# A change to a kernel

A Trainium2 kernel in Tile. Each change is traced through the code before it is run; then its result is given, and at the end why.

## The inputs

From the reference program:

~~~python
D_MODEL = 2048
BATCH = 1
SEQ = 512
DEPTH = 2
GRID_W = 64
CTX_LEN = 256
N_MIXERS = 2
N_LRU = (DEPTH + 1) // 2
N_ATT = DEPTH // 2
LRU_WIDTH = D_MODEL
LRU_BLOCKS = 16
LRU_BLOCK = LRU_WIDTH // LRU_BLOCKS
LRU_C = 8.0
CONV_W = 4
CONV_PAD = (2, 1)
ATT_HEAD_DIM = 64
ATT_HEADS = D_MODEL // (2 * ATT_HEAD_DIM)
ATT_V_DIM = 2 * ATT_HEAD_DIM
ATT_WIDTH = ATT_HEADS * ATT_V_DIM
ROPE_FREQS = ATT_HEAD_DIM // 4
ROPE_BASE = 10000.0
Q_BLOCK = 128
EPS = 1e-6
kernel_name = "hybrid_rglru_diffattn_dit_block"
_drawn_inputs = setup_inputs
def setup_inputs(seed: int = 0) -> dict:
    key = jax.random.key(seed)
    ks = jax.random.split(key, 24)
    f32 = jnp.float32
    D, W = D_MODEL, LRU_WIDTH
    u = jax.random.uniform(ks[11], (N_LRU, 2, W), f32, 0.9, 0.999)
    a = u ** (1.0 / LRU_C)
    return {
        "x": jax.random.normal(ks[0], (BATCH, SEQ, D), f32),
        "c": jax.random.normal(ks[1], (BATCH, D), f32),
        "ctx": jax.random.normal(ks[2], (BATCH, CTX_LEN, D), f32),
        "c_ctx": jax.random.normal(ks[3], (D,), f32),
        "mod_w": jax.random.normal(ks[4], (DEPTH, D, 3 * D), f32) * (0.5 * D ** -0.5),
        "mod_b": jax.random.normal(ks[5], (DEPTH, 3 * D), f32) * 0.01,
        "norm_g": 1.0 + 0.1 * jax.random.normal(ks[6], (DEPTH, D), f32),
        "lru_w_in": jax.random.normal(ks[7], (N_LRU, D, 2 * W), f32) * D ** -0.5,
        "lru_conv_w": jax.random.normal(ks[8], (N_LRU, CONV_W, W), f32) * CONV_W ** -0.5,
        "lru_conv_b": jax.random.normal(ks[9], (N_LRU, W), f32) * 0.01,
        "lru_gate_w": jax.random.normal(ks[10], (N_LRU, 2, 2, LRU_BLOCKS, LRU_BLOCK, LRU_BLOCK), f32) * LRU_BLOCK ** -0.5,
        "lru_gate_b": jax.random.normal(ks[12], (N_LRU, 2, 2, LRU_BLOCKS, LRU_BLOCK), f32) * 0.01,
        "lru_lambda": jnp.log(a) - jnp.log1p(-a),
        "lru_w_out": jax.random.normal(ks[13], (N_LRU, W, D), f32) * W ** -0.5,
        "att_w_in": jax.random.normal(ks[14], (N_ATT, D, 4 * ATT_WIDTH), f32) * D ** -0.5,
        "att_q_norm": 1.0 + 0.1 * jax.random.normal(ks[15], (N_ATT, ATT_HEAD_DIM), f32),
        "att_k_norm": 1.0 + 0.1 * jax.random.normal(ks[16], (N_ATT, ATT_HEAD_DIM), f32),
        "att_lambda": 0.1 * jax.random.normal(ks[17], (N_ATT, 4, ATT_HEAD_DIM), f32),
        "att_subln": 1.0 + 0.1 * jax.random.normal(ks[18], (N_ATT, ATT_V_DIM), f32),
        "att_w_out": jax.random.normal(ks[19], (N_ATT, ATT_WIDTH, D), f32) * ATT_WIDTH ** -0.5,
    }
def setup_inputs(seed=0):
    import zlib
    import numpy as np
    out = dict(_drawn_inputs(seed))
    spreads = {}
    factors = {'lru_conv_b': 3.042,
     'lru_gate_b': 8.0,
     'att_q_norm': 8.0,
     'att_k_norm': 8.0,
     'att_lambda': 8.0,
     'att_subln': 5.645}
    for name, (base, spread) in spreads.items():
        noise = np.random.default_rng([zlib.crc32(name.encode()), seed]).standard_normal(out[name].shape)
        drawn = base * np.exp(spread * noise) if base else spread * noise
        out[name] = __import__('jax').numpy.asarray(drawn.astype(out[name].dtype))
    for name, factor in factors.items():
        out[name] = (out[name] * factor).astype(out[name].dtype)
    return out
~~~

## The kernel

This version passes the check below. Parts that the changes do not touch are left out, as marked.

~~~python
import math
from contextlib import ExitStack
import numpy as np
import concourse.bass as bass
import concourse.tile as tile
from concourse import mybir
F32 = mybir.dt.float32
F32R = mybir.dt.float32r
I32 = mybir.dt.int32
AF = mybir.ActivationFunctionType
ALU = mybir.AluOpType
AX = mybir.AxisListType.X
PSUM = bass.MemoryType.PSUM
DRAM = bass.MemoryType.DRAM
D = 2048
SEQ, CTX = 512, 256
T = SEQ + CTX
KT = D // 128
NTOK = T // 128
NB = 16
HEADS = 16
HD = 64
GRID_W = 64
EPS = 1e-6
UL = SEQ + 4 + CTX
LAM_INIT = 0.8 - 0.6 * math.exp(-0.3)
class Kern:
    def __init__(self, ctx, tc, a):
        self.ctx, self.tc, self.nc, self.a = ctx, tc, tc.nc, a
        self.wn, self.wx = 0, None
    def split(self, raw, hi, lo, hi_eng, lo_eng):
        nc = self.nc
        if hi_eng is nc.scalar:
            nc.scalar.copy(hi, raw)
        else:
            hi_eng.tensor_copy(hi, raw)
        lo_eng.tensor_tensor(lo, raw, hi.bitcast(F32), op=ALU.subtract)
    def weights(self, src, shape, hi_eng=None, lo_eng=None):
        nc, wp = self.nc, self.wp
        raw = wp.tile([128, 1024], F32, tag="raw", bufs=2, name="wraw")
        nc.sync.dma_start(raw, src)
        self.wn += 1
        if self.wx is not None and self.wn % 6 == 0:
            h = self.wx.tile([128, 1024], F32R, tag="whx", name="wh")
            l = self.wx.tile([128, 1024], F32R, tag="wlx", name="wl")
        else:
            h = wp.tile([128, 1024], F32R, tag="wh", bufs=5, name="wh")
            l = wp.tile([128, 1024], F32R, tag="wl", bufs=5, name="wl")
        self.split(raw, h, l, hi_eng or nc.vector, lo_eng or nc.gpsimd)
        f = lambda t: t.rearrange("p (k c) -> p k c", k=shape[0])
        return f(h), f(l)
    def psum(self, name="ps"):
        return self.pp.tile([128, 512], F32, tag=self.pstag[0], bufs=self.pstag[1], name=name)
    def rsqrt(self, pool, v, n, pre, bufs=1):
        nc = self.nc
        tl = lambda k, dt=F32: pool.tile([128, n], dt, tag=pre + k, name=pre + k, bufs=bufs)
        y, t, i, w = tl("y"), tl("t"), tl("i", I32), tl("w")
        nc.vector.tensor_scalar(i, v.bitcast(I32), 1, None, op0=ALU.arith_shift_right)
        nc.vector.tensor_scalar(y.bitcast(I32), i, -1.0, float(0x5F3759DF), op0=ALU.mult, op1=ALU.add)
        nc.vector.tensor_scalar(w, v, -0.5, None, op0=ALU.mult)
        for _ in range(3):
            nc.vector.tensor_tensor(t, y, y, op=ALU.mult)
            nc.vector.tensor_tensor(t, t, w, op=ALU.mult)
            nc.vector.scalar_tensor_tensor(y, t, 1.5, y, op0=ALU.add, op1=ALU.mult)
        return y
    def mod_chunk(self, layer, ch, pool, bufs):
        nc = self.nc
        for _ in self.mod_units(layer, ch, pool, bufs):
            pass
        return self.part
    def mod_units(self, layer, ch, pool, bufs):
        nc = self.nc
        ps = self.psum("mps")
        for u in range(4):
            w = pool.tile([128, 4, 256], F32, tag="mw", bufs=bufs, name="mw")
            nc.sync.dma_start(w, self.a["mod_w"][layer, ch, u])
            for j in range(4):
                nc.tensor.matmul(ps[32 * j:32 * j + 32, :256], self.scT[:, 4 * u + j, :], w[:, j, :],
                                 start=(u == 0), stop=(u == 3), tile_position=(0, 32 * j))
            if u < 3:
                yield
        part = pool.tile([128, 256], F32, tag="mpart", bufs=2, name="mpart")
        nc.scalar.copy(part, ps[:, :256])
        self.part = part
        yield
    def mod_stream(self, pool):
        for ch in range(16):
            yield from self.mod_units(1, ch, pool, 2)
            self.mod_cols(1, self.part, ch)
    def mod_cols(self, layer, part, ch):
        nc = self.nc
        ps = self.psum("mcol")
        for s in range(2):
            nc.tensor.matmul(ps[:, 2 * s:2 * s + 2], part[:, 128 * s:128 * s + 128], self.sel, start=True, stop=True)
        for s in range(2):
            c = 2 * ch + s
            kt = c % 16
            b = self.mb[:, layer, c:c + 1]
            if c < 16:
                nc.vector.tensor_scalar(self.AB[layer][kt][:, 2:4], ps[:, 2 * s:2 * s + 2], b, None, op0=ALU.add)
            else:
                t = self.cp.tile([128, 2], F32, tag="mt", bufs=2, name="mt")
                nc.vector.tensor_scalar(t, ps[:, 2 * s:2 * s + 2], b, 1.0, op0=ALU.add, op1=ALU.add)
                nc.vector.tensor_scalar(self.AB[layer][kt][:, 0:2], t, self.ng[:, layer, kt:kt + 1], None, op0=ALU.mult)
    def run(self):
        ctx, tc, nc, a = self.ctx, self.tc, self.nc, self.a
        self.cp = cp = ctx.enter_context(tc.tile_pool(name="cp", bufs=1))
        self.wp = ctx.enter_context(tc.tile_pool(name="wp", bufs=1))
        self.ctx3 = ctx.enter_context(ExitStack())
        self.hp = self.ctx3.enter_context(tc.tile_pool(name="hp", bufs=1))
        self.dp = ctx.enter_context(tc.tile_pool(name="dp", bufs=1, space=DRAM))
        self.consts()
        with tc.tile_pool(name="pp", bufs=1, space=PSUM) as self.pp:
            self.pstag = ("ps", 8)
            early = self.prologue()
            self.phase1(early)
            rest, done = self.phase2()
        self.phase3(rest, done)
        self.phase4()
    def cload(self, name, shape, src=None, eng=None):
        t = self.cp.tile(shape, F32, tag=name, name=name)
        (eng or self.nc.scalar).dma_start(t, self.a[name] if src is None else src)
        return t
    def consts(self):
        nc, cp, a = self.nc, self.cp, self.a
        cT = self.cload("cT", [128, 16, 2])
        self.ident = self.cload("ident", [128, 128])
        self.sel = self.cload("sel", [128, 2])
        self.selb = self.cload("selb", [128, 2, 128])
        self.mb = self.cload("mod_bT", [128, 2, 32])
        self.ng = self.cload("norm_gT", [128, 2, 16])
        self.scT = cp.tile([128, 16, 32], F32, tag="scT", name="scT")
        nc.gpsimd.memset(self.scT, 0.0)
        th = cp.tile([128, 16, 2], F32, tag="cth", name="cth")
        nc.scalar.activation(th, cT, AF.Tanh, scale=0.5)
        nc.vector.tensor_scalar(th, th, 0.5, 0.5, op0=ALU.mult, op1=ALU.add)
        nc.vector.tensor_tensor(self.scT[:, :, 0:2], th, cT, op=ALU.mult)
        self.AB = [[cp.tile([128, 4], F32, tag=f"ab{l}_{k}", name=f"ab{l}_{k}") for k in range(16)] for l in range(2)]
        self.convw = self.cload("conv_wT", [128, 16, 4])
        self.convb = self.cload("conv_bT", [128, 16])
        self.gb = self.cload("gate_bT", [128, 16, 4])
        self.lam = self.cload("lambdaT", [128, 32])
    def htiles(self, kt):
        return [self.htile(kt, g) for g in range(2)]
    def htile(self, kt, g):
        return self.hp.tile([128, 2, 384], F32R, tag=f"h{kt}{g}", name=f"h{kt}{g}")
    def h_evac(self, layer, kt, g, ps, h, pool):
        nc = self.nc
        ab = self.AB[layer][kt]
        t = pool.tile([128, 512], F32, tag="tmp", bufs=2, name="het")[:, :384]
        for (c0, c1, m) in (((0, 384, 0),) if g == 0 else ((0, 128, 0), (128, 384, 1))):
            nc.scalar.activation(t[:, c0:c1], ps[:, c0:c1], AF.Identity,
                                 scale=ab[:, m:m + 1], bias=ab[:, 2 + m:3 + m])
        self.split(t, h[:, 0, :], h[:, 1, :], nc.vector, nc.gpsimd if g else nc.vector)
    def norm_group(self, layer, g, kts, xt, pool):
        nc = self.nc
        for kt in kts:
            ps = self.psum("tps")
            for i in range(3):
                nc.tensor.transpose(ps[:, 128 * i:128 * i + 128], xt[3 * g + i][:, 128 * kt:128 * kt + 128], self.ident)
            self.h[kt][g] = self.htile(kt, g)
            self.h_evac(layer, kt, g, ps, self.h[kt][g], pool)
    def prologue(self):
        nc, tc, a = self.nc, self.tc, self.a
        early = {}
        with tc.tile_pool(name="pro", bufs=1) as pool:
            xt = []
            ss = self.cp.tile([128, 2, NTOK], F32, tag="ss0", name="ss0")
            for i in range(NTOK):
                t = pool.tile([128, D], F32, tag=f"x{i}", name=f"x{i}")
                nc.sync.dma_start(t, a["x"][128 * i:128 * i + 128] if i < 4 else a["ctx"][128 * (i - 4):128 * (i - 3)])
                xt.append(t)
                for f in range(2):
                    junk = self.wp.tile([128, 1024], F32, tag="raw", bufs=2, name="junk")
                    nc.scalar.activation(junk, t[:, 1024 * f:1024 * f + 1024], AF.Square,
                                         accum_out=ss[:, f, i:i + 1])
            v = self.cp.tile([128, NTOK], F32, tag="v0", name="v0")
# ... lines 178 to 180 left out
            for i in range(NTOK):
                nc.vector.tensor_scalar(xt[i], xt[i], r[:, i:i + 1], None, op0=ALU.mult)
            self.h = [[None, None] for _ in range(KT)]
            wu = {}
            def mods(j):
                for ch in (2 * j, 2 * j + 1, 8 + 2 * j, 9 + 2 * j):
                    yield from self.mod_units(0, ch, pool, 4)
                    self.mod_cols(0, self.part, ch)
# ... lines 189 to 209 left out
    def proj_mm(self, ps, w, wk, kt):
        nc = self.nc
        wh, wl = w[0][:, wk, :], w[1][:, wk, :]
        h = self.h[kt]
        first, last = kt == 0, kt == KT - 1
        for g in range(2):
            nc.tensor.matmul(ps[g][:, :384], wh, h[g][:, 0, :], start=first, stop=False)
        for g in range(2):
            nc.tensor.matmul(ps[g][:, :384], wh, h[g][:, 1, :], start=False, stop=False)
        for g in range(2):
            nc.tensor.matmul(ps[g][:, :384], wl, h[g][:, 0, :], start=False, stop=last)
    def proj(self, s):
        ps = [self.psum("proj") for _ in range(2)]
        for u in range(2):
            w = self.weights(self.a["w_in"][s, u], (8, 128))
            for k in range(8):
                self.proj_mm(ps, w, k, 8 * u + k)
            self.slots += 64 / 56
            while self.slots >= 1:
                next(self.stream, None)
                self.slots -= 1
        return ps
    def phase1(self, early):
# ... lines 233 to 235 left out
        t = {k: cp.tile([128, 32], F32, tag="sp" + k, name="sp" + k) for k in "abcd"}
# ... lines 237 to 250 left out
        sp = [cp.tile([128, 32], F32, tag=f"sp{i}", name=f"sp{i}") for i in range(2)]
        nc.vector.tensor_scalar(sp[0], t["d"], 8.0, None, op0=ALU.mult)
        nc.vector.tensor_scalar(sp[1], t["d"], -8.0, None, op0=ALU.mult)
        gbh = cp.tile([128, 16, 4], F32, tag="gbh", name="gbh")
        nc.vector.tensor_scalar(gbh, self.gb, 0.5, None, op0=ALU.mult)
        self.yd = [self.dp.tile([128, 2, T], F32, tag=f"yd{b}", name=f"yd{b}") for b in range(NB)]
        with tc.tile_pool(name="p1", bufs=1) as pool:
            up = [pool.tile([128, UL + 4], F32, tag=f"up{i}", name=f"up{i}") for i in range(2)]
# ... lines 259 to 269 left out
            for _ in self.stream:
                pass
    def lru_block(self, b, u, go, pool, sp, gbh):
        nc, a = self.nc, self.a
        cw = self.convw
        tl = lambda tag, bufs, n=UL, dt=F32: pool.tile([128, n], dt, tag=tag, bufs=bufs, name=tag)
        xc = tl("xc", 2)
        nc.gpsimd.tensor_scalar(xc, u[:, 2:2 + UL], cw[:, b, 2:3], self.convb[:, b:b + 1], op0=ALU.mult, op1=ALU.add)
        for k in (0, 1, 3):
            nc.vector.scalar_tensor_tensor(xc, u[:, k:k + UL], cw[:, b, k:k + 1], xc, op0=ALU.mult, op1=ALU.add)
        xh, xl = tl("xh", 1, dt=F32R), tl("xl", 1, dt=F32R)
        self.split(xc, xh, xl, nc.vector, nc.vector)
        if b % 2 == 0:
            raw = self.wp.tile([128, 1024], F32, tag="raw", bufs=2, name="graw")
            nc.sync.dma_start(raw, a["gate_w"][b // 2])
            self.gates = tl("gh", 1, 1024, F32R), tl("gl", 1, 1024, F32R)
            self.split(raw, *self.gates, nc.vector, nc.gpsimd)
        gh, gl = (t[:, 512 * (b % 2):512 * (b % 2) + 512] for t in self.gates)
        H2 = UL // 2
        r = [tl(f"r{d}", 1) for d in range(2)]
        ig = [tl(f"i{d}", 1) for d in range(2)]
        for q in range(4):
            d, kind = q // 2, q % 2
            wh, wl = gh[:, 128 * q:128 * q + 128], gl[:, 128 * q:128 * q + 128]
            for s in range(2):
                c = slice(H2 * s, H2 * s + H2)
                ps = self.psum("gps")
                nc.tensor.matmul(ps[:, :H2], wh, xh[:, c], start=True, stop=False)
                nc.tensor.matmul(ps[:, :H2], wh, xl[:, c], start=False, stop=False)
                nc.tensor.matmul(ps[:, :H2], wl, xh[:, c], start=False, stop=True)
                if kind == 0:
                    nc.scalar.activation(r[d][:, c], ps[:, :H2], AF.Sigmoid, bias=self.gb[:, b, q:q + 1])
                else:
                    nc.scalar.activation(ig[d][:, c], ps[:, :H2], AF.Tanh, bias=gbh[:, b, q:q + 1], scale=0.5)
        sg = tl("sg", 1, T)
        for g in range(2):
            nc.scalar.activation(sg[:, 384 * g:384 * g + 384], go[g][:, :384], AF.Tanh, scale=0.5)
        for g in range(2):
            c = slice(384 * g, 384 * g + 384)
            nc.vector.scalar_tensor_tensor(sg[:, c], sg[:, c], 1.0, go[g][:, :384], op0=ALU.add, op1=ALU.mult)
        hs = []
        for d in range(2):
# ... lines 312 to 323 left out
            if d == 0:
                nc.vector.tensor_tensor_scan(h[:, SEQ:T], at[:, C0:C0 + CTX], uu[:, C0:C0 + CTX], 0.0,
                                             op0=ALU.mult, op1=ALU.add)
                nc.vector.tensor_tensor_scan(h[:, 0:SEQ], at[:, 0:SEQ], uu[:, 0:SEQ], h[:, T - 1:T],
                                             op0=ALU.mult, op1=ALU.add)
            else:
                nc.vector.tensor_tensor_scan(h[:, SEQ:T][:, ::-1], at[:, C0:C0 + CTX][:, ::-1],
                                             uu[:, C0:C0 + CTX][:, ::-1], 0.0, op0=ALU.mult, op1=ALU.add)
                nc.vector.tensor_tensor_scan(h[:, 0:SEQ][:, ::-1], at[:, 0:SEQ][:, ::-1], uu[:, 0:SEQ][:, ::-1],
                                             h[:, SEQ:SEQ + 1], op0=ALU.mult, op1=ALU.add)
            hs.append(h)
        y = hs[0][:, :T]
        nc.vector.tensor_tensor(y, y, hs[1][:, :T], op=ALU.add)
        nc.vector.tensor_tensor(y, y, sg, op=ALU.mult)
        yhl = tl("yhl", 1, 2 * T, F32R)
        self.split(y, yhl[:, :T], yhl[:, T:], nc.vector, nc.vector)
        nc.scalar.dma_start(self.yd[b].rearrange("p x t -> p (x t)"), yhl.bitcast(F32))
    def mod_gate(self, layer, n, pool, nm):
        nc = self.nc
        gt = pool.tile([128, nm, 512], F32, tag="gt", name="gt")
        mbg = pool.tile([128, 512], F32, tag="mbg", name="mbg")
        nc.sync.dma_start(mbg, self.a["mod_bg"][layer:layer + 1, 512 * n:512 * n + 512].partition_broadcast(128))
        self.gt = gt
        for f in range(2):
            yield from self.mod_units(layer, 16 + 2 * n + f, pool, 2)
            ps = self.psum("gps")
            c = slice(256 * f, 256 * f + 256)
            for m in range(nm):
                nc.tensor.matmul(ps[:, 256 * m:256 * m + 256], self.selb[:, m, :], self.part, start=True, stop=True)
            for m in range(nm):
                nc.vector.tensor_tensor(gt[:, m, c], ps[:, 256 * m:256 * m + 256], mbg[:, c], op=ALU.add)
    def out_mm(self, acc, w, k, kt, tiles):
        nc = self.nc
        wh, wl = w[0][:, k, :], w[1][:, k, :]
        for t in tiles:
            y = self.h[kt][t // 3]
            c = slice(128 * (t % 3), 128 * (t % 3) + 128)
            nc.tensor.matmul(acc[t], y[:, 0, c], wh, start=(kt == 0), stop=False)
            nc.tensor.matmul(acc[t], y[:, 0, c], wl, start=False, stop=False)
            nc.tensor.matmul(acc[t], y[:, 1, c], wh, start=False, stop=(kt == KT - 1))
    def phase2(self):
        nc, tc, a = self.nc, self.tc, self.a
        for kt in range(KT):
            for g in range(2):
                self.h[kt][g] = self.htile(kt, g)
                nc.gpsimd.dma_start(self.h[kt][g], self.yd[kt][:, :, 384 * g:384 * g + 384])
        self.x1d = [self.dp.tile([128, D], F32, tag=f"x1d{t}", name=f"x1d{t}") for t in range(4)]
        poolb = tc.tile_pool(name="p2b", bufs=1, side="right")
        pb = poolb.__enter__()
        with tc.tile_pool(name="p2", bufs=1) as pool:
            xt = []
            for i in range(NTOK):
                t = (pool if i < 3 else pb).tile([128, D], F32, tag=f"x{i}", name=f"x1_{i}")
                nc.scalar.dma_start(t, a["x"][128 * i:128 * i + 128] if i < 4 else a["ctx"][128 * (i - 4):128 * (i - 3)])
                xt.append(t)
            ss = [pb.tile([128, 3, 4], F32, tag=f"ss{g}", name=f"ss{g}") for g in range(2)]
            norm = iter(())
            for n in range(4):
                gate = self.mod_gate(0, n, pool, 2)
                for grp in ((range(6),) if n < 3 else (range(3), range(3, 6))):
                    acc = {t: self.psum("acc") for t in grp}
                    for u in range(8):
                        w = self.weights(a["w_out"][n, u], (2, 512))
                        for k in range(2):
                            self.out_mm(acc, w, k, 2 * u + k, grp)
                        next(gate, None)
                        if u >= 3:
                            for _ in range(4):
                                next(norm, None)
                    for _ in gate:
                        pass
                    for _ in norm:
                        pass
                    gt = self.gt
                    c = slice(512 * n, 512 * n + 512)
                    for t in grp:
                        tmp = pb.tile([128, 512], F32, tag="tmp", bufs=2, name="tmp")
                        nc.vector.tensor_tensor(tmp, acc[t], gt[:, int(t >= 4), :], op=ALU.mult)
                        nc.vector.tensor_tensor(xt[t][:, c], xt[t][:, c], tmp, op=ALU.add)
                        nc.scalar.activation(tmp, xt[t][:, c], AF.Square, accum_out=ss[t // 3][:, t % 3, n:n + 1])
                        if t < 4:
                            nc.scalar.dma_start(self.x1d[t][:, c], xt[t][:, c])
                    if n == 3:
                        g = grp[0] // 3
                        v = pb.tile([128, 3], F32, tag=f"v{g}", name=f"v{g}")
                        nc.vector.tensor_reduce(v, ss[g], axis=AX, op=ALU.add)
                        nc.vector.tensor_scalar(v, v, 1.0 / D, EPS, op0=ALU.mult, op1=ALU.add)
                        r = self.rsqrt(pb, v, 3, f"rs{g}")
                        for i in range(3):
                            nc.vector.tensor_scalar(xt[3 * g + i], xt[3 * g + i], r[:, i:i + 1], None, op0=ALU.mult)
                        norm = self.norm1(g, xt, pb)
        return norm, lambda: poolb.__exit__(None, None, None)
    def norm1(self, g, xt, pool):
        for kt in range(KT):
            self.norm_group(1, g, (kt,), xt, pool)
            yield
    def att_tables(self, pool, tmp):
        nc, a = self.nc, self.a
        ld = lambda name, shape, src: self.load(pool if name in ("nlam", "sub") else tmp, name, shape, src)
        cos, sin = ld("cos", [128, 4, 64], a["cosT"]), ld("sin", [128, 4, 64], a["sinT"])
        self.cg, self.sg = {}, {}
        for nm, sc, nt in (("q", 0.125, 4), ("k", 1.0, 6)):
            g = ld("g" + nm, [128, 64], a["att_" + nm + "_norm"].partition_broadcast(128))
            if sc != 1.0:
                nc.vector.tensor_scalar(g, g, sc, None, op0=ALU.mult)
            cg = pool.tile([128, nt, 64], F32, tag="cg" + nm, name="cg" + nm)
# ... lines 430 to 432 left out
            sg = pool.tile([128, 4, 64], F32, tag="sg" + nm, name="sg" + nm)
            v = lambda t: t.rearrange("p t (x h f) -> p (t x) h f", h=2, f=16)
            g2 = g.rearrange("p (x h f) -> p x h f", h=2, f=16)
            for t in range(4):
                for h in range(2):
                    x = slice(2 * t, 2 * t + 2)
                    nc.vector.tensor_tensor(v(sg)[:, x, h, :], v(sin)[:, x, h, :], g2[:, :, 1 - h, :], op=ALU.mult)
            self.cg[nm], self.sg[nm] = cg, sg
        lv = ld("lv", [128, 4, 64], a["att_lambda"].partition_broadcast(128))
        pr = ld("pr", [128, 2, 64], None)
# ... lines 443 to 452 left out
    def load(self, pool, name, shape, src):
        t = pool.tile(shape, F32, tag=name, name=name)
        if src is not None:
            self.nc.scalar.dma_start(t, src)
        return t
    def qkv_mm(self, w, t):
        nc = self.nc
        ps = self.ppool.tile([128, 256], F32, tag="pj", bufs=2, name="pj")
        c = slice(128 * (t % 3), 128 * (t % 3) + 128)
        for kt in range(KT):
            wh, wl = (x[:, kt % 4, :] for x in w[kt // 4])
            h = self.h[kt][t // 3]
            nc.tensor.matmul(ps, h[:, 0, c], wh, start=(kt == 0), stop=False)
            nc.tensor.matmul(ps, h[:, 0, c], wl, start=False, stop=False)
            nc.tensor.matmul(ps, h[:, 1, c], wh, start=False, stop=(kt == KT - 1))
        return ps
    def qk_norm(self, raw, nt, nm):
        nc = self.nc
        n = 2 * nt
        x3 = raw.rearrange("p t (c d) -> p (t c) d", d=64)
        two = self.pa.tile([128, 2, 768], F32, tag="p", bufs=1, name="two")
# ... lines 474 to 476 left out
        v = self.pa.tile([128, n], F32, tag="qv" + nm, name="qv" + nm)
# ... lines 478 to 480 left out
        tmp = self.pa.tile([128, 512], F32, tag="rt", bufs=1, name="rt")
# ... lines 482 to 492 left out
    def parts(self, raw, nt, tag):
        nc = self.nc
        t = self.pa.tile([128, nt, 2, 2, 64], F32R, tag=tag, name="parts")
        self.split(raw.rearrange("p t (c d) -> p t c d", d=64), t[:, :, :, 0, :], t[:, :, :, 1, :], nc.vector, nc.vector)
        return t.bitcast(F32)
    def k_channels(self, kraw, k):
        nc = self.nc
        s = self.parts(kraw, 6, "athl")
        for c in range(2):
            for t0, n in ((0, 4), (4, 2)):
                ps = self.ppool.tile([128, 512], F32, tag="tr", bufs=2, name="ktr")
                for t in range(n):
                    nc.tensor.transpose(ps[:, 128 * t:128 * t + 128], s[:, t0 + t, c, :, :].rearrange("p x d -> p (x d)"),
                                        self.ident)
                nc.scalar.copy(k[:, c, 128 * t0:128 * (t0 + n)], ps[:, :128 * n])
    def q_channels(self, qraw, q):
        nc = self.nc
        s = self.parts(qraw, 4, "y2hl")
        for c in range(2):
            ps = self.ppool.tile([128, 512], F32, tag="tr", bufs=2, name="qtr")
            for t in range(4):
                nc.tensor.transpose(ps[:, 128 * t:128 * t + 128], s[:, t, c, :, :].rearrange("p x d -> p (x d)"),
                                    self.ident)
            for x in range(2):
                for u in range(2):
                    o, i = q[64 * u:64 * u + 64, x, c, :], ps[64 * x:64 * x + 64, :]
                    if x:
                        nc.vector.tensor_copy(o, i)
                    else:
                        nc.scalar.copy(o, i)
    def scores(self, q, k, qt, st):
        nc = self.nc
        ps = self.ppool.tile([128, 1536], F32, tag="sc", bufs=1, name="sc")
        for c, cuts in ((0, (0, 512, 768)), (1, (0, 256, 768))):
            for n0, n1 in zip(cuts, cuts[1:]):
                o = ps[:, 768 * c + n0:768 * c + n1]
                for x in range(2):
                    nc.tensor.matmul(o, q[:, x, c, 128 * qt:128 * qt + 128], k[:, c, n0:n1], start=(x == 0), stop=(x == 1))
        mx = self.pa.tile([128, 2], F32, tag="mx", bufs=2, name="mx")
        nc.vector.tensor_reduce(mx, ps.rearrange("p (c k) -> p c k", c=2), axis=AX, op=ALU.max, negate=True)
        p = self.pa.tile([128, 2, 768], F32, tag="p", bufs=1, name="p")
        l1 = self.pa.tile([128, 2], F32, tag="l1", bufs=2, name="l1")
        for c, acc in ((0, st["l0"][:, qt:qt + 1]), (1, l1[:, 0:1])):
            nc.scalar.activation(p[:, c, :], ps[:, 768 * c:768 * c + 768], AF.Exp, bias=mx[:, c:c + 1], accum_out=acc)
        nc.vector.reciprocal(l1[:, 1:2], l1[:, 0:1])
        nc.vector.tensor_scalar(l1[:, 0:1], l1[:, 1:2], st["l0"][:, qt:qt + 1], self.nlam, op0=ALU.mult, op1=ALU.mult)
# ... lines 539 to 541 left out
    def attend_t(self, st):
        nc = self.nc
        at = st["at"]
        hl = self.pa.tile([128, 2, 768], F32R, tag="athl", bufs=1, name="athl")
        for c0, k in ((0, 4), (4, 2)):
            ps = self.ppool.tile([128, 512], F32, tag="tr", bufs=2, name="atr")
            for t in range(k):
                nc.tensor.transpose(ps[:, 128 * t:128 * t + 128], at[:, 128 * (c0 + t):128 * (c0 + t) + 128], self.ident)
            c = slice(128 * c0, 128 * (c0 + k))
            self.split(ps[:, :128 * k], hl[:, 0, c], hl[:, 1, c], nc.scalar, nc.vector)
        st["athl"] = hl
    def attend_v(self, v, qt, st):
        nc = self.nc
        hl = st["athl"]
        o = self.ppool.tile([128, 256], F32, tag="o", bufs=1, name="o")
        for t in range(6):
            nc.tensor.matmul(o, hl[:, 0, 128 * t:128 * t + 128], v[:, t, :], start=(t == 0), stop=False)
        for t in range(6):
            nc.tensor.matmul(o[:, 0:128], hl[:, 1, 128 * t:128 * t + 128], v[:, t, 0:128], start=False, stop=(t == 5))
        ot = st["o"][:, qt, :]
        nc.scalar.copy(ot, o[:, 128:256])
        nc.vector.tensor_tensor(ot, ot, o[:, 0:128], op=ALU.add)
        j = self.pa.tile([128, 128], F32, tag="oj", bufs=1, name="oj")
        nc.scalar.activation(j, ot, AF.Square, accum_out=st["so"][:, qt:qt + 1])
    def finish(self, st):
        nc, pa = self.nc, self.pa
        v = pa.tile([128, 4], F32, tag="fv", name="fv")
        nc.vector.tensor_tensor(v, st["l0"], st["l0"], op=ALU.mult)
        nc.vector.tensor_scalar(v, v, EPS, None, op0=ALU.mult)
        nc.vector.scalar_tensor_tensor(v, st["so"], 1.0 / 128, v, op0=ALU.mult, op1=ALU.add)
        r = self.rsqrt(pa, v, 4, "fr")
        o, g = st["o"], st["g"]
        for qt in range(4):
            nc.vector.scalar_tensor_tensor(o[:, qt, :], o[:, qt, :], r[:, qt:qt + 1], g[:, qt, :], op0=ALU.mult, op1=ALU.mult)
    def finish_t(self, hd, st):
        nc, pa = self.nc, self.pa
        o = st["o"]
        ps = self.ppool.tile([128, 512], F32, tag="tr", bufs=2, name="otr")
        for qt in range(4):
            nc.tensor.transpose(ps[:, 128 * qt:128 * qt + 128], o[:, qt, :], self.ident)
        y = pa.tile([128, 512], F32, tag="rt", bufs=1, name="y2")
        nc.scalar.activation(y, ps, AF.Copy, scale=self.sub)
        hl = pa.tile([128, 2, 512], F32R, tag="y2hl", name="y2hl")
        self.split(y, hl[:, 0, :], hl[:, 1, :], nc.vector, nc.vector)
        nc.sync.dma_start(self.y2d[hd], hl.bitcast(F32))
    def phase3(self, rest, done):
        nc, tc, a = self.nc, self.tc, self.a
        self.y2d = [self.dp.tile([128, 2, 512], F32, tag=f"y2d{h}", name=f"y2d{h}") for h in range(HEADS)]
        pa = self.p3a = self.ctx3.enter_context(tc.tile_pool(name="p3a", bufs=1))
        self.ppool = self.pp = self.ctx3.enter_context(tc.tile_pool(name="pp3", bufs=1, space=PSUM, reuse_waits="tile"))
        self.pstag = ("tr", 2)
        with tc.tile_pool(name="p3t", bufs=1) as tmp:
            self.att_tables(pa, tmp)
        self.wx = self.p3a = self.ctx3.enter_context(tc.tile_pool(name="p3c", bufs=1, reuse_waits="tile"))
        prev = None
        for hd in range(HEADS + 1):
            prev = self.head(hd, prev, rest, done)
        self.wx = None
        self.ctx3.close()
    def head(self, hd, prev, rest, done):
        nc, a = self.nc, self.a
        first, last = hd == 0, hd == HEADS
        st = {}
        def task(slot):
            if first:
                if slot == 2:
                    for _ in rest:
                        pass
            else:
                i = slot - 2
                if slot == 1:
                    self.q_channels(prev["qraw"], prev["q"])
                if 1 <= i <= 4:
                    self.attend_t(prev)
                if 0 <= i <= 3:
                    self.scores(prev["q"], prev["k"], i, prev)
                if 1 <= i <= 4:
                    self.attend_v(prev["v"], i - 1, prev)
                if slot == 7:
                    self.finish(prev)
                if slot == 9:
                    self.finish_t(hd - 1, prev)
            if slot == 8 and not last:
                self.k_channels(kraw, st["k"])
        if last:
            for slot in range(10):
                task(slot)
            return None
        kraw = self.p3a.tile([128, 6, 128], F32, tag="kraw", name="kraw")
        v = st["v"] = self.p3a.tile([128, 6, 256], F32R, tag="v", bufs=2, name="v")
        w = [self.weights(a["w_kv"][hd, u], (4, 256), None, nc.vector if u % 2 else None) for u in range(4)]
        for t in range(6):
            ps = self.qkv_mm(w, t)
            nc.scalar.copy(kraw[:, t, :], ps[:, 0:128])
            self.split(ps[:, 128:256], v[:, t, 0:128], v[:, t, 128:256], nc.scalar, nc.vector)
            task(t)
        if first:
            done()
            self.pa = self.ctx3.enter_context(self.tc.tile_pool(name="p3b", bufs=1, side="right"))
        pa = self.pa
        self.qk_norm(kraw, 6, "k")
        st["k"] = self.p3a.tile([128, 2, 768], F32R, tag="k", name="k")
        g = st["g"] = pa.tile([128, 4, 128], F32, tag="g", bufs=2, name="g")
        qraw = st["qraw"] = pa.tile([128, 4, 128], F32, tag="qraw", name="qraw")
        st["q"] = self.p3a.tile([128, 2, 2, 512], F32R, tag="q", name="q")
        st["l0"] = pa.tile([128, 4], F32, tag="l0", bufs=2, name="l0")
        st["so"] = pa.tile([128, 4], F32, tag="so", bufs=2, name="so")
        w = [self.weights(a["w_qg"][hd, u], (4, 256), None, nc.vector if u % 2 else None) for u in range(4)]
        for t in range(4):
            ps = self.qkv_mm(w, t)
            nc.scalar.copy(qraw[:, t, :], ps[:, 0:128])
            nc.scalar.activation(g[:, t, :], ps[:, 128:256], AF.Tanh, scale=0.5)
            nc.vector.scalar_tensor_tensor(g[:, t, :], g[:, t, :], 1.0, ps[:, 128:256], op0=ALU.add, op1=ALU.mult)
            task(6 + t)
        self.qk_norm(qraw, 4, "q")
        st["o"] = pa.tile([128, 4, 128], F32, tag="o", name="ot")
        return st
    def phase4(self):
        nc, tc, a = self.nc, self.tc, self.a
        with tc.tile_pool(name="p4", bufs=1) as pool, tc.tile_pool(name="pp4", bufs=1, space=PSUM, reuse_waits="tile") as self.pp:
            self.pstag = ("ps", 8)
            y = []
            for h in range(HEADS):
                t = pool.tile([128, 2, 512], F32R, tag=f"y{h}", name=f"y{h}")
                nc.gpsimd.dma_start(t, self.y2d[h])
                y.append(t)
            for n in range(4):
                gate = self.mod_gate(1, n, pool, 2)
                acc = [self.psum("acc") for _ in range(4)]
                xr = [pool.tile([128, 512], F32, tag="xr", bufs=8, name="xr") for _ in range(4)]
                c = slice(512 * n, 512 * n + 512)
                for t in range(4):
                    nc.sync.dma_start(xr[t], self.x1d[t][:, c])
                for u in range(8):
                    w = self.weights(a["w_o"][n, u], (2, 512))
                    for k in range(2):
                        kt = 2 * u + k
                        wh, wl = w[0][:, k, :], w[1][:, k, :]
                        for t in range(4):
                            m = slice(128 * t, 128 * t + 128)
                            nc.tensor.matmul(acc[t], y[kt][:, 0, m], wh, start=(kt == 0), stop=False)
                            nc.tensor.matmul(acc[t], y[kt][:, 0, m], wl, start=False, stop=False)
                            nc.tensor.matmul(acc[t], y[kt][:, 1, m], wh, start=False, stop=(kt == KT - 1))
                    next(gate, None)
                for _ in gate:
                    pass
                for t in range(4):
                    tmp = pool.tile([128, 512], F32, tag="tmp", bufs=2, name="tmp")
                    nc.vector.tensor_tensor(tmp, acc[t], self.gt[:, 0, :], op=ALU.mult)
                    nc.vector.tensor_tensor(xr[t], xr[t], tmp, op=ALU.add)
                    nc.scalar.dma_start(a["out"][128 * t:128 * t + 128, c], xr[t])
def tables():
    rows = SEQ // GRID_W
    row = np.repeat(np.arange(rows), GRID_W).astype(np.float32)
    col = np.tile(np.arange(GRID_W), rows).astype(np.float32)
    inv = np.float32(10000.0) ** (-np.arange(16, dtype=np.float32) / np.float32(16))
    ang = np.stack([row[:, None] * inv, col[:, None] * inv], axis=1)
    cos, sin = np.cos(ang), np.sin(ang)
    ct = np.stack([cos, cos], axis=2).reshape(SEQ, 64)
    st = np.stack([-sin, sin], axis=2).reshape(SEQ, 64)
    return ct.astype(np.float32), st.astype(np.float32)
def layout(inp):
    f = {k: np.asarray(v) for k, v in inp.items()}
    c = np.ascontiguousarray
    o = {}
    o["x"] = c(f["x"][0])
    o["ctx"] = c(f["ctx"][0])
    o["cT"] = c(np.stack([f["c"][0], f["c_ctx"]], -1).reshape(16, 128, 2).transpose(1, 0, 2))
    o["mod_w"] = c(f["mod_w"].reshape(2, 4, 4, 128, 24, 256).transpose(0, 4, 1, 3, 2, 5))
# ... lines 711 to 725 left out
    wo = lambda w: c(w.reshape(8, 2, 128, 4, 512).transpose(3, 0, 2, 1, 4).reshape(4, 8, 128, 1024))
    o["w_o"] = wo(f["att_w_out"][0])
    wi = f["att_w_in"][0].reshape(4, 4, 128, 4, 16, 128).transpose(4, 0, 2, 1, 3, 5)
    o["w_kv"] = c(wi[:, :, :, :, 1:3]).reshape(16, 4, 128, 1024)
# ... lines 730 to 737 left out
    o["w_out"] = wo(f["lru_w_out"][0])
    return o
def kernel(**inputs):
    import concourse.bacc as bacc
    from concourse.bass_utils import run_bass_kernel_spmd
    nc = bacc.Bacc("TRN2", target_bir_lowering=False, num_devices=1, dynamic_dma_scratch_size=2048)
    arrays = layout(inputs)
    a = {k: nc.dram_tensor(k, v.shape, F32, kind="ExternalInput").ap() for k, v in arrays.items()}
    a["out"] = nc.dram_tensor("out", (SEQ, D), F32, kind="ExternalOutput").ap()
    with tile.TileContext(nc) as tc, ExitStack() as ctx:
        Kern(ctx, tc, a).run()
    r = run_bass_kernel_spmd(nc, [arrays], core_ids=[0])
    return np.asarray(r.results[0]["out"]).reshape(1, SEQ, D)
~~~

## The check

Each version is built for the chip and then run in the instruction-level simulator with its race detector on. The run must end, and the outputs must be finite and agree with the reference within bounds. A version can fail by a data race, a semaphore race, a deadlock, NaN or inf, wrong values, a read of memory that it has not written, or a refusal by the build. The simulator fills memory that was never written with NaN and refuses most reads of bytes that still belong to an earlier tile. Tile gives a tile its slot at its first write; tiles of one tag take their slots in the order in which the code first writes them, while other ready work may be reordered; a deadlock over slots is found when the kernel is built.

## Change 1, to the kernel above

~~~diff
--- before.py
+++ after.py
@@ -27,7 +27,7 @@
 class Kern:
     def __init__(self, ctx, tc, a):
         self.ctx, self.tc, self.nc, self.a = ctx, tc, tc.nc, a
-        self.wn, self.wx = 0, None
+        self.wn, self.wx, self.gt = 0, None, {}
     def split(self, raw, hi, lo, hi_eng, lo_eng):
         nc = self.nc
         if hi_eng is nc.scalar:
@@ -106,8 +106,8 @@
         ctx, tc, nc, a = self.ctx, self.tc, self.nc, self.a
         self.cp = cp = ctx.enter_context(tc.tile_pool(name="cp", bufs=1))
         self.wp = ctx.enter_context(tc.tile_pool(name="wp", bufs=1))
-        self.ctx3 = ctx.enter_context(ExitStack())
-        self.hp = self.ctx3.enter_context(tc.tile_pool(name="hp", bufs=1))
+        self.ctx3 = ExitStack()
+        self.hp = ctx.enter_context(tc.tile_pool(name="hp", bufs=1))
         self.dp = ctx.enter_context(tc.tile_pool(name="dp", bufs=1, space=DRAM))
         self.consts()
         with tc.tile_pool(name="pp", bufs=1, space=PSUM) as self.pp:
@@ -338,12 +338,12 @@
         yhl = tl("yhl", 1, 2 * T, F32R)
         self.split(y, yhl[:, :T], yhl[:, T:], nc.vector, nc.vector)
         nc.scalar.dma_start(self.yd[b].rearrange("p x t -> p (x t)"), yhl.bitcast(F32))
-    def mod_gate(self, layer, n, pool, nm):
-        nc = self.nc
-        gt = pool.tile([128, nm, 512], F32, tag="gt", name="gt")
+    def mod_gate(self, layer, n, pool, nm, gbufs=1):
+        nc = self.nc
+        gt = pool.tile([128, nm, 512], F32, tag="gt", bufs=gbufs, name="gt")
         mbg = pool.tile([128, 512], F32, tag="mbg", name="mbg")
         nc.sync.dma_start(mbg, self.a["mod_bg"][layer:layer + 1, 512 * n:512 * n + 512].partition_broadcast(128))
-        self.gt = gt
+        self.gt[n] = gt
         for f in range(2):
             yield from self.mod_units(layer, 16 + 2 * n + f, pool, 2)
             ps = self.psum("gps")
@@ -352,17 +352,21 @@
                 nc.tensor.matmul(ps[:, 256 * m:256 * m + 256], self.selb[:, m, :], self.part, start=True, stop=True)
             for m in range(nm):
                 nc.vector.tensor_tensor(gt[:, m, c], ps[:, 256 * m:256 * m + 256], mbg[:, c], op=ALU.add)
-    def out_mm(self, acc, w, k, kt, tiles):
+    def out_mm(self, acc, w, k, kt, tiles, first=0, last=KT - 1):
         nc = self.nc
         wh, wl = w[0][:, k, :], w[1][:, k, :]
         for t in tiles:
-            y = self.h[kt][t // 3]
-            c = slice(128 * (t % 3), 128 * (t % 3) + 128)
-            nc.tensor.matmul(acc[t], y[:, 0, c], wh, start=(kt == 0), stop=False)
-            nc.tensor.matmul(acc[t], y[:, 0, c], wl, start=False, stop=False)
-            nc.tensor.matmul(acc[t], y[:, 1, c], wh, start=False, stop=(kt == KT - 1))
+            yh, yl = self.ycols(kt, t)
+            nc.tensor.matmul(acc[t], yh, wh, start=(kt == first), stop=False)
+            nc.tensor.matmul(acc[t], yh, wl, start=False, stop=False)
+            nc.tensor.matmul(acc[t], yl, wh, start=False, stop=(kt == last))
+    def hcols(self, kt, t):
+        y = self.h[kt][t // 3]
+        c = slice(128 * (t % 3), 128 * (t % 3) + 128)
+        return y[:, 0, c], y[:, 1, c]
     def phase2(self):
         nc, tc, a = self.nc, self.tc, self.a
+        self.ycols = self.hcols
         for kt in range(KT):
             for g in range(2):
                 self.h[kt][g] = self.htile(kt, g)
@@ -394,7 +398,7 @@
                         pass
                     for _ in norm:
                         pass
-                    gt = self.gt
+                    gt = self.gt[n]
                     c = slice(512 * n, 512 * n + 512)
                     for t in grp:
                         tmp = pb.tile([128, 512], F32, tag="tmp", bufs=2, name="tmp")
@@ -581,9 +585,41 @@
             nc.tensor.transpose(ps[:, 128 * qt:128 * qt + 128], o[:, qt, :], self.ident)
         y = pa.tile([128, 512], F32, tag="rt", bufs=1, name="y2")
         nc.scalar.activation(y, ps, AF.Copy, scale=self.sub)
+        if hd == HEADS - 1:
+            yg, y3 = self.ytiles(hd)
+            self.split(y[:, :384], yg[:, 0, :], yg[:, 1, :], nc.vector, nc.vector)
+            self.split(y[:, 384:], y3[:, 0, :], y3[:, 1, :], nc.vector, nc.vector)
+            return
         hl = pa.tile([128, 2, 512], F32R, tag="y2hl", name="y2hl")
         self.split(y, hl[:, 0, :], hl[:, 1, :], nc.vector, nc.vector)
         nc.sync.dma_start(self.y2d[hd], hl.bitcast(F32))
+    def ytiles(self, hd):
+        if self.y[hd] is None:
+            g = self.hp.tile([128, 2, 384], F32R, tag=f"h{hd}0", name=f"y{hd}")
+            if hd % 3 == 0:
+                self.y3 = self.hp.tile([128, 3, 2, 128], F32R, tag=f"h{hd // 3}1", name=f"y3{hd}")
+            self.y[hd] = g, self.y3[:, hd % 3]
+        return self.y[hd]
+    def ylast(self, kt, t):
+        y = self.y[kt][t // 3]
+        c = slice(128 * (t % 3), 128 * (t % 3) + 128)
+        return y[:, 0, c], y[:, 1, c]
+    def early_out(self):
+        nc, a = self.nc, self.a
+        last = HEADS - 1
+        self.o0 = [self.hp.tile([128, 512], F32, tag=f"h{8 + t}1", name=f"part{t}") for t in range(4)]
+        for pair in ((0, 1), (2, 3)):
+            acc = {t: self.ppool.tile([128, 512], F32, tag="pj", bufs=2, name="acc") for t in pair}
+            for u in range(8):
+                w = self.weights(a["w_o"][0, u], (2, 512))
+                for k in range(2):
+                    if 2 * u + k < last:
+                        self.out_mm(acc, w, k, 2 * u + k, pair, last=last - 1 if pair[0] == 0 else last)
+                yield
+            if pair[0] == 0:
+                for t in pair:
+                    nc.scalar.copy(self.o0[t], acc[t])
+        self.w15, self.accb = w, acc
     def phase3(self, rest, done):
         nc, tc, a = self.nc, self.tc, self.a
         self.y2d = [self.dp.tile([128, 2, 512], F32, tag=f"y2d{h}", name=f"y2d{h}") for h in range(HEADS)]
@@ -624,8 +660,28 @@
             if slot == 8 and not last:
                 self.k_channels(kraw, st["k"])
         if last:
+            self.y = [None] * HEADS
+            self.ycols = self.ylast
+            for h in range(HEADS - 1):
+                yg, y3 = self.ytiles(h)
+                nc.gpsimd.dma_start(yg, self.y2d[h][:, :, 0:384])
+                nc.gpsimd.dma_start(y3, self.y2d[h][:, :, 384:512])
+            fill = self.early_out()
             for slot in range(10):
+                for _ in range(2 if 1 <= slot <= 6 else 1):
+                    next(fill, None)
                 task(slot)
+            for _ in fill:
+                pass
+            kt = HEADS - 1
+            acc = {t: self.ppool.tile([128, 512], F32, tag="tr", bufs=2, name="acc") for t in (0, 1)}
+            self.out_mm(self.accb, self.w15, 1, kt, (2, 3))
+            self.out_mm(acc, self.w15, 1, kt, (0, 1), first=kt)
+            for t in range(4):
+                if t < 2:
+                    nc.vector.tensor_tensor(self.o0[t], self.o0[t], acc[t], op=ALU.add)
+                else:
+                    nc.scalar.copy(self.o0[t], self.accb[t])
             return None
         kraw = self.p3a.tile([128, 6, 128], F32, tag="kraw", name="kraw")
         v = st["v"] = self.p3a.tile([128, 6, 256], F32R, tag="v", bufs=2, name="v")
@@ -658,38 +714,36 @@
         return st
     def phase4(self):
         nc, tc, a = self.nc, self.tc, self.a
-        with tc.tile_pool(name="p4", bufs=1) as pool, tc.tile_pool(name="pp4", bufs=1, space=PSUM, reuse_waits="tile") as self.pp:
+        xr, gate = {}, {}
+        def begin(n):
+            gate[n] = self.mod_gate(1, n, pool, 1, 2)
+            xr[n] = [pool.tile([128, 512], F32, tag="xr", bufs=8, name="xr") for _ in range(4)]
+            for t in range(4):
+                nc.sync.dma_start(xr[n][t], self.x1d[t][:, 512 * n:512 * n + 512])
+        def end(n, acc):
+            for _ in gate[n]:
+                pass
+            for t in range(4):
+                tmp = pool.tile([128, 512], F32, tag="tmp", bufs=2, name="tmp")
+                nc.vector.tensor_tensor(tmp, acc[t], self.gt[n][:, 0, :], op=ALU.mult)
+                nc.vector.tensor_tensor(xr[n][t], xr[n][t], tmp, op=ALU.add)
+                nc.scalar.dma_start(a["out"][128 * t:128 * t + 128, 512 * n:512 * n + 512], xr[n][t])
+        with tc.tile_pool(name="p4", bufs=1, reuse_waits="tile") as pool, \
+                tc.tile_pool(name="pp4", bufs=1, space=PSUM, reuse_waits="tile") as self.pp:
             self.pstag = ("ps", 8)
-            y = []
-            for h in range(HEADS):
-                t = pool.tile([128, 2, 512], F32R, tag=f"y{h}", name=f"y{h}")
-                nc.gpsimd.dma_start(t, self.y2d[h])
-                y.append(t)
-            for n in range(4):
-                gate = self.mod_gate(1, n, pool, 2)
+            for n in range(1, 4):
                 acc = [self.psum("acc") for _ in range(4)]
-                xr = [pool.tile([128, 512], F32, tag="xr", bufs=8, name="xr") for _ in range(4)]
-                c = slice(512 * n, 512 * n + 512)
-                for t in range(4):
-                    nc.sync.dma_start(xr[t], self.x1d[t][:, c])
+                begin(n - 1 if n == 1 else n)
                 for u in range(8):
                     w = self.weights(a["w_o"][n, u], (2, 512))
                     for k in range(2):
-                        kt = 2 * u + k
-                        wh, wl = w[0][:, k, :], w[1][:, k, :]
-                        for t in range(4):
-                            m = slice(128 * t, 128 * t + 128)
-                            nc.tensor.matmul(acc[t], y[kt][:, 0, m], wh, start=(kt == 0), stop=False)
-                            nc.tensor.matmul(acc[t], y[kt][:, 0, m], wl, start=False, stop=False)
-                            nc.tensor.matmul(acc[t], y[kt][:, 1, m], wh, start=False, stop=(kt == KT - 1))
-                    next(gate, None)
-                for _ in gate:
-                    pass
-                for t in range(4):
-                    tmp = pool.tile([128, 512], F32, tag="tmp", bufs=2, name="tmp")
-                    nc.vector.tensor_tensor(tmp, acc[t], self.gt[:, 0, :], op=ALU.mult)
-                    nc.vector.tensor_tensor(xr[t], xr[t], tmp, op=ALU.add)
-                    nc.scalar.dma_start(a["out"][128 * t:128 * t + 128, c], xr[t])
+                        self.out_mm(acc, w, k, 2 * u + k, range(4))
+                    for _ in range(2 if n == 1 else 1):
+                        next(gate[n - 1 if n == 1 and u < 4 else n], None)
+                    if u == 3 and n == 1:
+                        end(0, self.o0)
+                        begin(1)
+                end(n, acc)
 def tables():
     rows = SEQ // GRID_W
     row = np.repeat(np.arange(rows), GRID_W).astype(np.float32)
~~~

### Trace

1. Hunks, in order.
- `__init__`: `self.gt` becomes a dict.
- `run`: `ctx3` is a bare `ExitStack`; `hp` moves to `ctx` and outlives phase 3.
- `mod_gate`: `gbufs` for tag `gt`; the tile is stored as `self.gt[n]`.
- `out_mm`: operands come from `ycols`; `first`/`last` parameters; new `hcols`.
- `phase2`: sets `ycols`, reads `self.gt[n]`.
- `finish_t`: head 15 splits straight into SBUF `hp` tiles, without a DRAM store.
- `ytiles`, `ylast`, `early_out`: tags `h{hd}0`, `h{hd//3}1`, `h81`..`h111`; PSUM tag `pj` at width 512.
- `head`, last call: y loads, interleaved output group 0, final matmuls into two `tr` banks for tiles 0, 1 and into the two open `pj` banks for tiles 2, 3.
- `phase4`: groups 1..3 only; group 0 is finished from `self.o0`; `p4` takes `reuse_waits="tile"`.

2. Pool lifetimes. `ctx3` now receives p3a, pp3, p3c and p3b, and `self.ctx3.close()` still ends phase 3. `hp` opens before all of them, so nesting stays last-in first-out. Is space lost in phase 4? `hp` holds 32 tags of 3 KiB = 96 KiB, `wp` 8+20+20 = 48 KiB. The printed p4 tags are `mw` 8, `mpart` 2, `gt` 4, `mbg` 2, `xr` 16, `tmp` 4 = 36 KiB. That makes 180 KiB plus `cp`, whose visible tiles are small; the Trainium skill's SBUF page gives about 208 KiB usable. The old 64 KiB of y tiles is gone, so there is room.

3. Phase 2. `self.gt[n] = gt` runs on the first `next(gate, None)` at u=0, before `gt = self.gt[n]`. For n=3 the second group finds the same key. `hcols` returns the slices formerly inlined, and the defaults give start at kt 0 and stop at kt 15, as before.

4. Tag collisions in `hp`. Could `h{hd}0` meet another name? kt=1,g=0 gives `h10`, kt=10 gives `h100`/`h101`, kt=11 gives `h110`/`h111`; digits stay distinct. `y3` uses `h01`..`h51` (15//3 = 5) and the partial sums use `h81`, `h91`, `h101`, `h111`, so they do not overlap. Sizes: 2x384 = 768, 3x2x128 = 768, and 512 is smaller. The previous occupants are layer-1 h tiles, last read by `qkv_mm` in head 15, written earlier in the code. The new first writes wait on those reads. Nothing in head 16 calls `qkv_mm`, so no stale handle in `self.h` is read.

5. Who writes y? For h in 0..14 the two gpsimd DMAs fill all 384+128 columns from `y2d[h]`. `y2d[14]` is stored by `finish_t(14)` at slot 9 of head 15, before these loads in the code, so Tile orders the DRAM read after the store. The F32-to-F32R load is issued from gpsimd, matching the DMA page's rule that a float32r destination is a cast and belongs on SWDGE. For hd 15, `ytiles(15)` allocates `h150` and a fresh `h51`; columns 0..383 go to `yg`, 384..511 to `y3[:, 0]`, hi and lo both. `y2d[15]` is neither written nor read. The unwritten thirds of the last `y3` are also unread: `self.y[15]` holds only index 0.

6. `ylast`: t=0,1,2 take `yg` at 0, 128, 256; t=3 gives t//3 = 1, the `y3` slice [128,2,128], with c = 0:128. Shapes agree with a 128-column stationary operand.

7. `early_out` by hand. Nexts: slot 0 one, slots 1–6 two each, slots 7–9 one each = 16. Yields: 8 per pair, 16. First next: u=0, kt 0 and 1 for tiles 0,1. Ninth next (slot 4): copies `acc` 0,1 to `o0`, then pair (2,3) u=0. Sixteenth (slot 9): pair (2,3) u=7, only kt 14, before `task(9)`. The trailing `for _ in fill` sets `self.w15, self.accb`. Pair one stops at kt 14; pair two has `last=15`, so no stop yet.

8. Is `w15` overwritten? After it is loaded, no `weights` call occurs before the final `out_mm`, and its index k=1 is kt 15. If it landed in `whx`, p3c is still open, so the operand is alive.

9. PSUM in head 16: `sc` 3 banks, `tr` 2, `pj` 2, `o` 1 = 8. Widening `pj` from 1 KiB to 2 KiB matters only if slots were smaller than a bank; Tile pads PSUM to one bank, so the count holds. Pair one's banks are freed by `nc.scalar.copy(self.o0[t], acc[t])` before pair two's first write. Each open group owns its bank, so no `start` clears another group's bits, which the PSUM page warns about.

10. Slot cycle? Pair two keeps `pj` until the end, but tasks in head 16 use only `tr`, `sc`, `o`. The last `acc` pair takes `tr` after `otr`, whose only reader is `nc.scalar.activation(y, ps, AF.Copy, ...)`, which needs neither. The gpsimd y loads wait on head 15 work, which waits on nothing from head 16. No cycle forms.

11. Sums. `accb` gets kt 15 with start False, stop True. The new `acc` has `first=kt`: its first matmul starts, its third stops. `o0[0..1]` adds kt 15, one PSUM input to VectorE; `o0[2..3]` is copied. Each kt enters once, for all four tiles.

12. Phase 4, n=1. `begin(0)`; two nexts for u=0..3 = 8 on `gate[0]`, whose yields number 8; `end(0, self.o0)` drains the last add. `begin(1)` follows, then u=4..7 advance `gate[1]` eight times, then `end(1, acc)`. For n=2, 3 one next per u gives 8. `nm=1` writes `gt[:, 0]`, the only row read.

13. Does the ninth `ps` tile hang? In n=1, four `acc` stay live while gate 0 uses mps, gps, mps, gps and gate 1 needs four more. Under strict rotation the ninth would want an `acc` slot, and `acc` is read only after gate 1. Phase 2 settles it: six `acc` live with four gate tiles on 8 slots would also rotate onto a live accumulator, and that version builds. Tile takes a slot from those free, and four are.

14. Other slots: `xr` bufs 8 holds groups 0 and 1, and group 2 waits on the output DMAs of `end(0)`. `gt` bufs 2 lets gt[2] take gt[0]'s slot after `end(0)`. `mbg` is single, its next load following the previous gate's adds. p4 memory reuses closed p3 pools with per-tile waits, the option p3c already uses.

15. `att_tables`, `prologue`, `phase1`, `qk_norm` and parts of `scores` are left out; the printed diff does not alter them.

16. Weighing: no fault followed to a failure. The riskiest new access is the overwrite of live-looking `h` tags in head 16, closed by the last `qkv_mm` of head 15 preceding the `ytiles` writes. Next is gate 1's PSUM slot beside four live accumulators, closed by phase 2's pattern. The forecast is a pass, with remaining doubt about `reuse_waits` on p4.

Verdict before the run: it passes the check (chance of passing: 84 in 100).

### Result

The version passed the check.

## Why change 1 passed

A near version was refused by the build:

~~~text
AssertionError: tensor_tensor partition size mismatch: AP[0] has 128 partitions, AP[1] has 256 partitions
  line 802, in kernel: Kern(ctx, tc, a).run()
  line 119, in run: self.phase4()
  line 744, in phase4: end(0, self.part)
  line 728, in end: nc.vector.tensor_tensor(tmp, acc[t], self.gt[n][:, 0, :], op=ALU.mult)
~~~

From that version to this one:

~~~diff
--- before.py
+++ after.py
@@ -608,5 +608,5 @@
         nc, a = self.nc, self.a
         last = HEADS - 1
-        self.part = [self.hp.tile([128, 512], F32, tag=f"h{8 + t}1", name=f"part{t}") for t in range(4)]
+        self.o0 = [self.hp.tile([128, 512], F32, tag=f"h{8 + t}1", name=f"part{t}") for t in range(4)]
         for pair in ((0, 1), (2, 3)):
             acc = {t: self.ppool.tile([128, 512], F32, tag="pj", bufs=2, name="acc") for t in pair}
@@ -619,5 +619,5 @@
             if pair[0] == 0:
                 for t in pair:
-                    nc.scalar.copy(self.part[t], acc[t])
+                    nc.scalar.copy(self.o0[t], acc[t])
         self.w15, self.accb = w, acc
     def phase3(self, rest, done):
@@ -680,7 +680,7 @@
             for t in range(4):
                 if t < 2:
-                    nc.vector.tensor_tensor(self.part[t], self.part[t], acc[t], op=ALU.add)
+                    nc.vector.tensor_tensor(self.o0[t], self.o0[t], acc[t], op=ALU.add)
                 else:
-                    nc.scalar.copy(self.part[t], self.accb[t])
+                    nc.scalar.copy(self.o0[t], self.accb[t])
             return None
         kraw = self.p3a.tile([128, 6, 128], F32, tag="kraw", name="kraw")
@@ -742,5 +742,5 @@
                         next(gate[n - 1 if n == 1 and u < 4 else n], None)
                     if u == 3 and n == 1:
-                        end(0, self.part)
+                        end(0, self.o0)
                         begin(1)
                 end(n, acc)
~~~

The place most easily broken is the name that carries the group-0 sums from `early_out` into phase 4.

`mod_units` ends with `self.part = part`, a [128, 256] tile, and `mod_gate` reads `self.part` as a matmul operand. In phase 4, `gate[0]` is advanced twice in each of u = 0..3, which is 8 yields, before `end(0, ...)` is called. By then `mod_units` has assigned `self.part` twice.

The near version kept its list of four [128, 512] sums under that same name. Its `end(0, self.part)` therefore passed the last mod tile. `acc[t]` indexed that tile's first axis, which leaves a view whose leading dimension is 256. The message reports 128 against 256 partitions at `nc.vector.tensor_tensor(tmp, acc[t], ...)`; that AP[1] is `acc[t]` is likely, since the message does not name the operands.

The passing version stores the list as `self.o0`. The printed code assigns that name in `early_out` alone, so `end(0, self.o0)` gets the four sums, with kt 15 included by the add for t = 0, 1 and by the closed `accb` group for t = 2, 3.

The deciding rule is plain attribute overwriting, from the code; the message confirms the symptom.

On a chip. No chip run of this version is shown, and a pass in the simulator leaves that open.

The trace in hindsight. The forecast was right. 

The step nearest to the deciding fact is 12, which counts 8 nexts on `gate[0]` before `end(0, self.o0)`. It did not ask whether `mod_units` rewrites the attribute passed there, so the name clash that broke the near version was never tested. Step 16 ranked the reuse of `h` tags first.

The pass settles, for the build and simulator, the doubt about `reuse_waits` on `p4` and step 13's claim that a free PSUM slot is taken; that claim was inferred from phase 2. Step 10's list of PSUM tags rests partly on the left-out lines of `scores`, and step 2's total on `cp` tiles not all printed.

To carry over. When a change keeps tiles in an object attribute across calls to generators, search every method that those generators run for an assignment to the same attribute, and count whether one executes before the read.
